# A change to a kernel

A Trainium2 kernel in raw Bass. Each change is traced through the code before it is run; then its result is given, and at the end why.

## The inputs

From the reference program:

~~~python
D_MODEL = 1024
BATCH = 1
SEQ = 256
DEPTH = 2
CHUNK = 64
Q_BLOCK = 128
A_HEADS = 8
A_HEAD_DIM = 64
A_WIDTH = A_HEADS * A_HEAD_DIM
IDX_HEADS = 8
IDX_DIM = 64
TOPK_MAX = 256
B_HEADS = 8
B_Q_LORA = 384
B_KV_LORA = 256
B_NOPE = 64
B_ROPE = 32
B_QK = B_NOPE + B_ROPE
B_V = 64
B_WIDTH = B_HEADS * B_V
ROPE_BASE = 10000.0
REL_BUCKETS = 32
REL_MAX_DIST = 128
D_FF = 2816
CONV_W = 3
EPS = 1e-6
IN_SIZES = (A_WIDTH, A_WIDTH, A_WIDTH,
            IDX_HEADS * IDX_DIM, IDX_DIM, IDX_HEADS,
            B_Q_LORA, B_KV_LORA, B_ROPE,
            D_MODEL, D_MODEL)
IN_COLS = 3 * A_WIDTH + IDX_HEADS * IDX_DIM + IDX_DIM + IDX_HEADS + B_Q_LORA + B_KV_LORA + B_ROPE + 2 * D_MODEL
DEPTH_2 = 1
CTX_LEN = 256
GRID_W = 64
H_A = 4
DK_A = 128
DV_A = 128
C_A = H_A * DV_A
SHORT_CONV = 5
H_B = 8
N_B = 64
C_B = H_B * N_B
LORA_W = 64
LORA_A = 64
LORA_G = 128
A_COLS = 4 * C_A + 4 * H_A
B_COLS = 3 * C_B + 2 * LORA_W + 2 * LORA_A + LORA_G
N_GROUPS = 4
EXPERTS_PER_GROUP = 8
def setup_inputs(seed=0):
    out = dict(first_inputs(seed))
    for name, value in second_inputs(seed + 1).items():
        if name != "x":
            out[name + "_2"] = value
    return out
def setup_inputs(seed=0):
    import zlib
    import numpy as np
    out = dict(_drawn_inputs(seed))
    spreads = {}
    factors = {'rel_bias': 2.832,
     'a_q_norm': 8.0,
     'a_k_norm': 6.389,
     'b_cq_norm': 8.0,
     'b_ckv_norm': 7.262,
     'b_q_norm': 8.0,
     'b_k_norm': 8.0,
     'b_gate': 8.0,
     'conv_b': 3.935,
     'c_ctx_2': 23.728,
     'ada_b_2': 6.837,
     'norm_mix_g_2': 5.797,
     'norm_ffn_g_2': 23.212,
     'gdn_a_log_2': 4.444,
     'gdn_onorm_g_2': 49.494,
     'rwkv_w2_2': 36.0,
     'rwkv_a0_2': 8.0,
     'rwkv_a2_2': 3.142,
     'rwkv_k_k_2': 53.176,
     'rwkv_k_a_2': 6.174,
     'rwkv_lnx_g_2': 64.0,
     'rwkv_lnx_b_2': 200.0,
     'router_grp_b_2': 200.0,
     'router_exp_b_2': 64.0,
     'ctx_2': 8.0,
     'rwkv_w0_2': 8.0}
    for name, (base, spread) in spreads.items():
        noise = np.random.default_rng([zlib.crc32(name.encode()), seed]).standard_normal(out[name].shape)
        drawn = base * np.exp(spread * noise) if base else spread * noise
        out[name] = __import__('jax').numpy.asarray(drawn.astype(out[name].dtype))
    for name, factor in factors.items():
        out[name] = (out[name] * factor).astype(out[name].dtype)
    return out
~~~

## The kernel

This version passes the check below. Parts that the changes do not touch are left out, as marked.

~~~python
import math
from contextlib import ExitStack
from itertools import chain, zip_longest
import concourse.bass as bass
import numpy as np
from concourse import mybir
ALU = mybir.AluOpType
ACT_F = mybir.ActivationFunctionType
AX = mybir.AxisListType.X
F32 = mybir.dt.float32
U8 = mybir.dt.uint8
P = 128
# ... lines 13 to 21 left out
ROPE = 32
# ... lines 23 to 35 left out
RH = 8
N_EXP = 32
CH = 64
# ... lines 39 to 56 left out
def offsets(parts):
    out, at = {}, 0
# ... lines 59 to 61 left out
    out["all"] = at
    return out
COL = offsets([(f"{n}{l}", w) for l in range(DEPTH) for n, w in (
    ("mix", KD), ("ffn", KD), ("aq", 1), ("ak", 1), ("cq", 3), ("ckv", 2), ("bq", 1), ("bk", 1),
    ("conv", 4 * 2 * FT))] + [("ada_b", 48), ("c", KD), ("cc", KD), ("mix2", KD), ("ffn2", KD), ("gconv", 60)])
ROW = offsets([("mu", B_COLS), ("w0", 1024), ("a0", 1024), ("k_k", 512), ("k_a", 512), ("r_k", 512),
               ("lnx_g", 512), ("lnx_b", 512), ("a_log", 8), ("dt", 8), ("onorm", 128), ("rb", 36), ("fin", D)])
K1 = offsets([("ident", P), ("cos", TT * 16), ("sin", TT * 16), ("hidden", TT * S), ("bucket", 2 * S - 1), ("flip", P)])
# ... lines 70 to 76 stand in the diff
def kept_row(n):
    return 4 * (n % 8) + 64 * (n // 8 % 2)
def constants():
    k1 = np.zeros((P, K1["all"]), np.float32)
    k1[:, K1["ident"]:K1["ident"] + P] = np.eye(P)
    k1[:, K1["flip"]:K1["flip"] + P] = np.eye(P)[::-1]
    half = ROPE // 2
    inv = np.float32(10000.0) ** (-np.arange(half, dtype=np.float32) / np.float32(half))
    ang = np.arange(S, dtype=np.float32)[:, None] * inv[None, :]
    for m in range(TT):
        k1[:, K1["cos"] + m * 16:K1["cos"] + m * 16 + 16] = np.cos(ang[m * P:(m + 1) * P])
        k1[:, K1["sin"] + m * 16:K1["sin"] + m * 16 + 16] = np.sin(ang[m * P:(m + 1) * P])
        tq = m * P + np.arange(P)
        ok = (np.arange(S)[None, :] // 64) <= (tq // 64)[:, None]
        k1[:, K1["hidden"] + m * S:K1["hidden"] + (m + 1) * S] = np.where(ok, 0.0, HIDDEN)
    rel = np.arange(-(S - 1), S)
# ... lines 93 to 96 left out
    k1[bucket, K1["bucket"] + np.arange(2 * S - 1)] = 1.0
    k2a = np.zeros((P, K2A["all"]), np.float32)
    k2 = np.zeros((P, K2["all"]), np.float32)
    s, t = np.arange(P)[:, None], np.arange(P)[None, :]
    i, j = np.arange(P)[:, None] % CH, np.arange(CH)[None, :]
    def put_a(name, a):
        k2a[:, K2A[name]:K2A[name] + a.shape[1]] = a
    def put(name, a):
        k2[:, K2[name]:K2[name] + a.shape[1]] = a
    put_a("shift", 0.5 * (np.abs(s - t) == 1) - 1.0 * (s == t))
    put_a("shift_n", 0.5 * ((s == 0) & (t == P - 1)))
    put_a("shift_p", 0.5 * ((s == P - 1) & (t == 0)))
    put("reset16", np.broadcast_to(1.0 * (np.arange(T2 * P) % 16 != 0), (P, T2 * P)))
    put("reset4", np.broadcast_to(1.0 * (np.arange(T2 * P // 16) % 4 != 0), (P, T2 * P // 16)))
    for d in range(2):
        before = (s < t) if d == 0 else (s > t)
        same = s // CH == t // CH
# ... lines 114 to 116 left out
        put_a(f"cum{d}", 1.0 * incl - 1.0 * (early & same))
        put_a(f"cumx{d}", 1.0 * (before & same) - 1.0 * (early & same))
# ... lines 119 to 123 left out
        put_a(f"col3{d}", c3)
        near = (i < j) if d == 0 else (i > j)
        far = (i > j) if d == 0 else (i < j)
        put_a(f"strictT{d}", 1.0 * near)
        put_a(f"nstrictT{d}", -1.0 * near)
        put_a(f"inclT{d}", 1.0 * (near | (i == j)))
# ... lines 130 to 136 stand in the diff
    k3[:, K3["earlier"]:K3["earlier"] + P] = 1.0 * (s < t)
    k3[:, K3["iota"]:K3["iota"] + 512] = np.arange(512.0)
    k3[:, K3["slot"]:K3["slot"] + 1] = s
    k3[:, K3["skip"]:K3["skip"] + 8] = -1e6 * (s != kept_row(np.arange(8)))
    k3[:, K3["spare"]:K3["spare"] + 20] = np.where(s == kept_row(np.arange(20)), 2.0 * S + np.arange(20) % 16, 1e6)
    k3[:, K3["index"]:K3["index"] + 8] = np.arange(8.0)
    k3[:, K3["ones"]:K3["ones"] + P] = 1.0
    return k1, np.concatenate([k2a, k2, k3], 1)
# ... lines 145 to 148 left out
        self.bank = 0
# ... lines 150 to 152 left out
    def __init__(self, base, at=0):
        self.base, self.at = base, at
# ... lines 155 to 167 left out
def build(nc, stream, experts_in, experts_out, cols, rows, k1, k2, lora, x_in, ctx_in, rel_bias, out):
    sizes = slab_sizes()
    starts = np.concatenate([[0], np.cumsum(sizes)]).tolist()
    with ExitStack() as ctx:
# ... lines 172 to 178 left out
        cc = sb("columns", [P, COL["all"]])
# ... lines 180 to 183 left out
        bank = [pair[i // 2][:, i % 2, :] for i in range(8)]
# ... lines 185 to 211 left out
        def program(PE=None, DVE=None, ACT=None, POOL=None, SP=None):
# ... lines 213 to 262 left out
            def load_expert(g, mark=None):
# ... lines 264 to 266 left out
                full = expert_full[slot_of[g]] if w < N_EXP else extra_full[3 * ((w - N_EXP) // 2) + g % 3]
                slot = expert_slots[slot_of[g]]
                if w < N_EXP:
                    if SP:
                        if mark:
                            SP.wait_ge(done[mark[0]], mark[1])
                        if g % 3 < 2:
                            e = w + g % 3
                            SP.dma_start(slot, experts_in[P * e:P * e + P, :]).then_inc(full, 16)
                        else:
                            SP.dma_start(slot.rearrange("p (a b) -> p a b", a=2),
                                         experts_out[P * w:P * w + 2 * P, :].rearrange("(a p) b -> p a b", a=2))\
                                .then_inc(full, 16)
                elif POOL:
                    POOL.wait_ge(done[mark[0]], mark[1])
                    at = w - N_EXP
                    if g % 3 < 2:
                        row_ = bass.IndirectOffsetOnAxis(ap=rows_i[:, at + g % 3:at + g % 3 + 1], axis=0)
                        POOL.indirect_dma_start(out=slot, out_offset=None, in_=experts_in, in_offset=row_,
                                                bounds_check=N_EXP * P - 1, oob_is_err=False).then_inc(full, 16)
                    else:
                        for j in range(2):
                            row_ = bass.IndirectOffsetOnAxis(ap=rows_i[:, at + j:at + j + 1], axis=0)
                            POOL.indirect_dma_start(out=slot[:, 2 * D * j:2 * D * j + 2 * D], out_offset=None,
                                                    in_=experts_out, in_offset=row_,
                                                    bounds_check=N_EXP * P - 1, oob_is_err=False).then_inc(full, 16)
# ... lines 293 to 344 left out
            copy_act = lambda dst, src: nc.scalar.activation(dst, src, ACT_F.Copy)
            in_columns = lambda a: a.rearrange("p h n -> p (h n)")
            turn_blocks = lambda dst, src: nc.vector.transpose(in_columns(dst), in_columns(src))
            def pe_after(fn, *marks):
                if PE:
                    for who, n in marks:
                        PE.wait_ge(done[who], n)
                    fn().then_inc(pe_done, 1)
                c.pe += 1
                return "pe", c.pe
            def dve_after(fn, *marks):
                if DVE:
                    for who, n in marks:
                        DVE.wait_ge(done[who], n)
                    fn().then_inc(dve_done, 1)
                c.dve += 1
                return "dve", c.dve
            def act_after(fn, *marks):
                if ACT:
                    for who, n in marks:
                        ACT.wait_ge(done[who], n)
                    fn().then_inc(act_done, 1)
                c.act += 1
                return "act", c.act
            def pool_after(fn, *marks):
                if POOL:
                    for who, n in marks:
                        POOL.wait_ge(done[who], n)
                    fn().then_inc(pool_done, 1)
                c.pool += 1
                return "pool", c.pool
# ... lines 376 to 421 left out
            kc2 = get(3240)
# ... lines 423 to 437 left out
            def k2a(name, n=P, at=0):
                return kc2[:, K2A[name] + at:K2A[name] + at + n]
# ... lines 440 to 466 left out
            def modulation_products(j, b):
                g, part = divmod(j, 4)
# ... lines 469 to 505 left out
            def context_rows(mark):
                if SP:
                    SP.wait_ge(done[mark[0]], mark[1])
                    SP.dma_start(ctx_sb, ctx_in.rearrange("b (m p) d -> p (b m) d", p=P)).then_inc(ctx_full, 16)
                    SP.dma_start(kc2[:, 0:K2A["all"]], k2[:, 0:K2A["all"]]).then_inc(block2_full, 16)
# ... lines 511 to 1134 left out
            def project(T, s, w):
# ... lines 1136 to 1146 left out
                if b % 2:
                    part_mark[T, s] = out_act(b, lambda: copy_act(o, v), p)
                else:
                    part_mark[T, s] = out_dve(b, lambda: nc.vector.tensor_copy(o, v), p)
            def shift(s, seqs=(0, 1)):
                at = PARTS[s][0]
                for seq in seqs:
                    n = used_columns(s, seq)
                    both = []
                    for i in range(2):
# ... lines 1157 to 1159 left out
                        def products():
                            mm(bank[b][:, 0:n], k2a("shift"), bc[:, 2 * seq + i, at:at + n], start=True, stop=False)
                            return mm(bank[b][:, 0:n], k2a("shift_n" if i == 0 else "shift_p"),
# ... lines 1163 to 1205 left out
            chainmem = [get(4, RH, CH) for _ in range(2)]
# ... lines 1207 to 1211 left out
            rbs, rks, avs = [[get(RH, CH) for _ in range(2)] for _ in range(3)]
# ... lines 1213 to 1224 left out
            y = after_mu(TT, RH, CH)
            products_room = [pool_room, after_mu(512)]
            dcols = [[small(4, 3) for _ in range(2)] for _ in range(2)]
            bonus, bonus_add, rsk, stat = small(TT, RH), small(2, RH), small(T2, RH), small(4, RH)
# ... lines 1229 to 1244 left out
            for T in range(T2):
# ... lines 1246 to 1254 left out
                def low_out():
                    last = copy_act(flat(loT[:, T, :, :]), bank[b][:, 0:2 * P])
                    return copy_act(gT[:, T - 2, :], bank[b][:, 2 * P:3 * P]) if T >= 2 else last
# ... lines 1258 to 1271 left out
                    project(T, 2, w2)
                    if T == 3:
                        close_slab()
                    yield
                yield from shift(2)
            all4 = lambda a: a.unsqueeze(1).to_broadcast([P, 4, P])
# ... lines 1278 to 1283 stand in the diff
            def chain_unit(n, d):
                seq, step = divmod(n, 2)
                par, late = n % 2, seq == 1
                T = 2 * seq + (step if d == 0 else 1 - step)
                pr = pair[d]
                by_head = pr.rearrange("p g (i w n) -> p (g i) w n", i=4, w=2)
                by_chunk = pr.rearrange("p c (i w n) -> p c i w n", i=4, w=2)
                full = [pr[:, b, :].rearrange("p (h n) -> p h n", n=CH) for b in range(2)]
                X, Xt, Mt, Y, N0, Wt, U = Xs[d], Xts[d], Mts[d], Ys[d], N0s[d], Wts[d], Us[d]
                rb, rk, av, st, ak = rbs[d], rks[d], avs[d], states[d], Ys[d]
# ... lines 1294 to 1296 left out
                head_of = lambda q: 2 * (q % 4) + q // 4
                mask = lambda name: by8(k2a(f"{name}{d}", CH))
                ready, before = prepared[n, d], step_end.get((n - 1, d), (shifted[0], shifted[2]))
                first = 0 if d == 0 else 1
                def by_position(w, A, B):
                    for i in range(4):
                        for g, c_ in QUADS:
# ... lines 1304 to 1314 stand in the diff
                p = pe_after(key_products, *ready, *before)
                def key_masks():
                    last = tt(ak, by_head[:, :, 0, :], mask("strictT"), ALU.mult)
                    return tt(rk, by_head[:, :, 1, :], mask("inclT"), ALU.mult) if late else last
                m_keys = dve_after(key_masks, p)
                yield
                def turned_products():
                    last = by_position(0, bT, aT)
                    return by_position(1, bT, rT) if late else last
                p = pe_after(turned_products, m_keys)
                def turned_masks():
                    link(tt(Mt, by_head[:, :, 0, :], mask("nstrictT"), ALU.mult))
                    link(tt(Mt, Mt, by8(eye), ALU.add))
                    link(tt(Xt, Mt, mask("lv0T"), ALU.mult))
                    last = turn_blocks(X, Xt)
                    return tt(rb, by_head[:, :, 1, :], mask("inclT"), ALU.mult) if late else last
# ... lines 1331 to 1356 stand in the diff
                    for i in range(4):
                        for c_, g in QUADS:
                            q = 4 * g + i
                            last = mm(by_chunk[half[g], c_, i, 0, :], aa[half[c_], head_of(q), :], Xt[half[c_], q, :],
                                      start=True, stop=True)
                    return last
                p_wt = pe_after(keys_turned, m_xt)
                m_wt = act_after(lambda: copy_act(Wt, by_chunk[:, :, :, 0, :]), p_wt)
                yield
                moved = pr[:, 1, :].rearrange("p (w i n) -> p w i n", w=2, i=4)[:, 0, :, :]
                def state_values(c_):
                    for i in range(4):
                        for g in range(2):
                            h = 2 * i + g
                            last = mm(moved[half[g], i, :], kd[half[c_], h, :], v[half[c_], h, :], start=(i == 0), stop=False)
                    return last
                def values():
                    for q in range(RH):
                        for c_ in range(2):
                            mm(full[0][half[c_], q, :], Xt[half[c_], q, :], av[half[c_], head_of(q), :],
# ... lines 1377 to 1380 left out
                for c_ in (first, 1 - first):
                    hc = half[c_]
                    def correct(g):
                        for i in range(4):
                            last = mm(full[0][hc, 4 * g + i, :], Wt[half[g], c_, i, :], N0[half[g], c_, i, :],
# ... lines 1386 to 1390 left out
                    m_u = dve_after(lambda: nc.vector.tensor_copy(U[hc, :, :], full[0][hc, :, :]), p)
                    yield
                    def move():
                        if c_ != first:
                            state_values(c_)
                        for i in range(4):
                            for g in range(2):
                                last = mm(moved[half[g], i, :], bb[hc, 2 * i + g, :], U[hc, 4 * g + i, :],
# ... lines 1399 to 1409 left out
                if late:
                    def outputs():
                        for i in range(4):
                            for g in range(2):
                                q = 4 * g + i
                                for c_ in range(2):
                                    mm(by_head[half[c_], q, 0, :], rb[half[c_], q, :], U[half[c_], q, :],
                                       start=(i == 0), stop=False)
                                for c_ in range(2):
                                    last = mm(by_head[half[c_], q, 0, :], rk[half[c_], q, :], v[half[c_], head_of(q), :],
# ... lines 1420 to 1423 left out
                    def state_outputs():
                        for i in range(4):
                            for g, c_ in QUADS:
                                last = mm(by_head[half[c_], 4 * g + i, 0, :], rT[half[g], i, half[c_]],
                                          N0[half[g], c_, i, :], start=False, stop=(i == 3))
# ... lines 1429 to 1431 left out
                    o = by_head[:, :, 0, :].rearrange("p (g i) n -> p g i n", g=2)
                    if step == 0:
# ... lines 1434 to 1439 left out
            def prep_unit(n, d):
                seq, step = divmod(n, 2)
                par, late = n % 2, seq == 1
                T = 2 * seq + (step if d == 0 else 1 - step)
# ... lines 1444 to 1447 left out
                lo = half[d]
                room, free = prep_end.get(d, prep_start), step_end.get((n - 2, d), ())
# ... lines 1450 to 1454 left out
                p = pe_after(low_rank, *room)
                def unit_keys():
                    link(nc.gpsimd.tensor_tensor(kk, k, row("k_k"), ALU.mult))
                    return nc.gpsimd.tensor_tensor(heads(kk), heads(kk), rsk[:, T, :].unsqueeze(2).to_broadcast([P, RH, CH]),
                                                   ALU.mult)
                g_kk = pool_after(unit_keys, *room)
# ... lines 1461 to 1473 left out
                def running():
                    mm(b0[:, :], k2a(f"cum{d}"), lw, start=True, stop=True)
                    for i in range(4):
                        last = mm(b1[:, 3 * i:3 * i + 3], lw[:, P * i:P * i + P], k2a(f"col3{d}", 3), start=True, stop=True)
# ... lines 1478 to 1486 left out
                if late:
# ... lines 1488 to 1491 left out
                    g_bonus = (pool_after(bonus_fn, m_keys),)
# ... lines 1493 to 1503 left out
                p = pe_after(lambda: mm(b1[:, :], k2a(f"cumx{d}"), lw, start=True, stop=True), a_en)
# ... lines 1505 to 1527 left out
                a_at = act_after(lambda: copy_act(flat(aTs[par][d]), b1[:, :]), p)
                m_rt = ()
                if late:
                    m_rt = (act_after(lambda: copy_act(flat(rTs[par][d]), b0[:, :]), p),)
# ... lines 1532 to 1534 left out
                if late:
                    def bonus_sum():
                        if step == 0:
# ... lines 1538 to 1546 left out
                a_bt = act_after(lambda: copy_act(bTs[d], b0[:, :].rearrange("p (a b) -> p a b", a=4)), p, *used)
# ... lines 1548 to 1559 left out
            ntail = ROW["all"] - nrow
# ... lines 1561 to 1565 left out
            k2_again = Vk.rearrange("p a b c -> p (a b c)")[:, 0:K2["all"]]
# ... lines 1567 to 1573 left out
            rooms = [mid(6, RH, CH) for _ in range(3)]
# ... lines 1575 to 1591 left out
            if SP:
                for d in range(2):
                    SP.wait_ge(pe_done, step_end[2, d][0][1])
                SP.dma_start(rt_, rows[0:1, roff + nrow:roff + ROW["all"]].to_broadcast([P, ntail])).then_inc(tail_full, 16)
# ... lines 1596 to 1600 left out
                SP.dma_start(k2_again, k2[:, K2A["all"]:K2A["all"] + K2["all"]]).then_inc(tail_full, 16)
# ... lines 1602 to 1606 left out
            def finish_tile(m):
# ... lines 1608 to 1610 left out
                room = (lws[0], kks[0])[m]
# ... lines 1612 to 1632 left out
                m_y = dve_after(finish_y, a_std, p)
# ... lines 1634 to 1640 left out
                def columns_out():
                    for i in range(4):
                        o = ybT[:, i, :].rearrange("p (r w) -> p w r", w=64)[:, 32 * m:32 * m + 32, :]
                        last = copy_act(o, bk_[:, P * i:P * i + P].rearrange("p (w r) -> p w r", r=4))
# ... lines 1645 to 1653 left out
            def project(j, w):
                nonlocal zz_mark
                i, b = CONV_ORDER[j], CONV_BANKS[j % 3]
                def products():
                    for n, (k, part) in enumerate(K_BACK):
                        if j == 0:
                            PE.wait_ge(u_back[part], 32 if part == 0 else 16)
# ... lines 1661 to 1670 left out
                if i < 12:
                    f = first_token(i) // S
                    out_of[i] = act_after(lambda: copy_act(
                        raw[:, i, f:2, 2:S + 2], bank[b][:, f * S:2 * S].rearrange("p (a b) -> p a b", b=S)), p, *rwkv_end)
                else:
                    out_of[i] = act_after(lambda: nc.scalar.activation(zz[:, i - 12, :], bank[b][:, :], ACT_F.Silu), p)
                    z4 = zz[:, i - 12, :].rearrange("p (h n) -> p h n", h=4)
                    zz_mark = pool_after(lambda: nc.gpsimd.tensor_tensor(z4, z4, tail("onorm", P).unsqueeze(1).to_broadcast([P, 4, P]),
                                                               ALU.mult), out_of[i])
            def taps(i):
# ... lines 1681 to 1691 left out
                def smooth():
                    here = slice(first_token(i), T2 * P)
# ... lines 1694 to 1719 left out
            def inverse_root(at):
                first = first_token(at) // P
                part = rs[:, first:T2, at:at + 4]
                m = dve_after(lambda: nc.vector.tensor_scalar(
                    part, bank[2 if at else 1][:, 8 * first:8 * T2].rearrange("p (t n) -> p t n", n=8)[:, :, at:at + 4], EPS, None, ALU.add),
                    summed[at + 3])
                a = act_after(lambda: nc.scalar.activation(part, part, ACT_F.Sqrt), m)
                yield
                yield dve_after(lambda: nc.vector.reciprocal(part, part), a)
            def gates():
# ... lines 1730 to 1769 left out
                for d, o in enumerate((bk4, bk5)):
                    p = pe_after(lambda: turn_rows(o, gt, d), m_gt)
                    turned.append(act_after(lambda: copy_act(gcr[0:4, d, :], o[0:4, :]), p))
                def running(d):
                    n, nb = T2 * P, T2 * P // 16
                    reset, reset_b = k2n("reset16", n)[0:4, :], k2n("reset4", nb)[0:4, :]
                    way = slice(None, None, 1 if d == 0 else -1)
# ... lines 1777 to 1783 left out
                    here, prev = (slice(1, 4), slice(0, 3)) if d == 0 else (slice(0, 3), slice(1, 4))
# ... lines 1785 to 1837 left out
                for d, o in enumerate((bk4, bk5)):
                    p = pe_after(lambda: turn_rows(o, bk, d), m_order)
                    gates_end.append(act_after(lambda: copy_act(btr[0:4, d, :], o[0:4, :]), p))
# ... lines 1841 to 1859 left out
                nc.gpsimd.memset(one_col, 1.0)
                for d in range(2):
                    last = nc.gpsimd.memset(Ss[d][0].rearrange("p b c -> p (b c)"), 0.0)
                return last
            pads = pool_after(pad_columns, *rwkv_end)
            if POOL:
                POOL.wait_ge(tail_full, 32)
            together([convolve()] + [finish_tile(m) for m in range(TT)] + [gates()], [])
            conv_end = [smoothed[11], *[finished[m] for m in range(TT)]]
# ... lines 1869 to 1877 stand in the diff
                return slice(P * T + CH * c_, P * T + CH * c_ + CH)
            def in_chunks(o, A, B):
                for q in range(RH):
                    for c_ in range(2):
                        last = mm(o[half[c_], q, :], A[half[c_], q, :], B[half[c_], q, :], start=True, stop=True)
                return last
            turned_tile, ready, z_done, oy_mark, stream_free, read_mark = {}, {}, {}, {}, {}, {}
            def turn_tiles():
# ... lines 1886 to 1888 left out
                for T in range(T2):
                    tk = slice(P * T, P * T + P)
# ... lines 1891 to 1898 left out
                    a_v = act_after(lambda: copy_act(cv[:, 8:12, tk], four(bv)), p)
# ... lines 1900 to 1903 left out
            beta_made, decayed = {}, {}
# ... lines 1905 to 1908 left out
            def spread_rows(units, *into):
                for q, d, h, T in units:
                    for o, src in into:
                        for c_ in range(2):
                            last = mm(o[half[c_], q, :], ident[0:4, h:h + 1].to_broadcast([4, CH]),
                                      src[0:4, d, tokens(T, c_)], start=True, stop=True)
                return last
            def differences(n, E, sums):
                link(tt(E, sums, wide64(gc_of[:, n, :, :]), ALU.subtract))
                return tt(eight(E), eight(E), both_ways("inclT"), ALU.mult)
            def decays_ahead(n):
                B = bank[2 * (n % 2) + 1].rearrange("p (q n) -> p q n", n=CH)
                X, Y, EB, E = [rooms[n][:, i, :, :] for i in (0, 3, 4, 5)]
# ... lines 1922 to 1925 left out
                p = pe_after(lambda: spread_rows(units_of(n), (B, gcr)), *beta_made[n - 2], *conv_end)
                def scaled_masks():
                    nc.gpsimd.tensor_tensor(eight(Y), both_ways("strictT"), unit_rk(n), ALU.mult)
                    return nc.gpsimd.tensor_tensor(eight(X), both_ways("inclT"), unit_rk(n), ALU.mult)
                g_masks = pool_after(scaled_masks, p, *conv_end)
                yield
                m_diff = dve_after(lambda: differences(n, E, B), p)
                a_exp = act_after(lambda: nc.scalar.activation(E, E, ACT_F.Exp), m_diff)
                yield
                p = pe_after(lambda: spread_rows(units_of(n), (B, btr)), m_diff)
                yield
                m_beta = dve_after(lambda: tt(EB, E, B, ALU.mult), a_exp, p)
                g_strict = pool_after(lambda: nc.gpsimd.tensor_tensor(eight(EB), eight(EB), eight(Y), ALU.mult),
                                      m_beta, g_masks)
                m_incl = dve_after(lambda: tt(eight(E), eight(E), eight(X), ALU.mult), m_beta, g_masks)
                decayed[n] = (m_diff, m_incl, g_strict)
            def inverse(n):
                late = n >= 2
# ... lines 1944 to 1949 stand in the diff
                    g_masks = pool_after(lambda: nc.gpsimd.tensor_tensor(eight(Y), both_ways("strictT"), unit_rk(n), ALU.mult),
                                         p, *conv_end)
                    m_diff = dve_after(lambda: differences(n, E, A), p)
                    yield
                    a_exp = act_after(lambda: nc.scalar.activation(E, E, ACT_F.Exp), m_diff)
                    m_beta = dve_after(lambda: tt(EB, E, B, ALU.mult), a_exp, p)
                    beta_made[n] = (m_diff, m_beta)
                else:
                    while n not in decayed:
                        yield
                    m_diff, m_beta, g_masks = decayed[n]
                def products():
                    for q, d, h, T in units:
                        for c_ in range(2):
                            k_ = cv[:, 4 + h, tokens(T, c_)]
                            last = mm(A[half[c_], q, :], k_, k_, start=True, stop=True)
                    if late:
                        for q, d, h, T in units:
                            for c_ in range(2):
                                last = mm(B[half[c_], q, :], cv[:, 4 + h, tokens(T, c_)], cv[:, h, tokens(T, c_)],
                                          start=True, stop=True)
                    return last
                p = pe_after(products, m_diff, *([m_beta] if late else []), *conv_end, *stream_free.get(n - 2, ()))
# ... lines 1973 to 1978 stand in the diff
                    last = tt(eight(Xt), eight(Mt), both_ways("lv0T"), ALU.mult)
                    link(last)
                    return turn_blocks(X, Xt)
                m_turned = dve_after(turned_system, p, g_strict)
                if late:
# ... lines 1984 to 2003 stand in the diff
                m_scaled = dve_after(scaled, p)
                yield
                while any(tile_of(n, d) not in turned_tile for d in range(2)):
                    yield
                def keys_turned():
                    for q, d, h, T in units:
                        for c_ in range(2):
                            last = mm((A, B)[c_][:, q, :], kt[half[c_], T, h, :], EB[half[c_], q, :], start=True, stop=True)
                    return last
                p = pe_after(keys_turned, m_scaled, *[mk for d in range(2) for mk in turned_tile[tile_of(n, d)]])
                def negated():
                    nc.scalar.activation(X, A, ACT_F.Copy, scale=-1.0)
                    return nc.scalar.activation(Mt, B, ACT_F.Copy, scale=-1.0)
# ... lines 2017 to 2021 left out
            def recur(n, d):
                late, T = n >= 2, tile_of(n, d)
                tk = slice(P * T, P * T + P)
                Vb, Sb = [bank[4 + 2 * d + i].rearrange("p (h n) -> p h n", h=4) for i in range(2)]
                Wt, XtB, QKt = rooms[n][:, 0:2, :, :], rooms[n][:, 3, :, :], rooms[n][:, 5, :, :]
                U = rooms[n][:, 3:5, :, :].rearrange("p d q n -> p d (q n)")[:, d, :].rearrange("p (h n) -> p h n", h=4)
# ... lines 2028 to 2030 left out
                def values():
                    for h in range(4):
                        for c_ in range(2):
                            last = mm(Vb[half[c_], h, :], XtB[half[c_], 4 * d + h, :], cv[half[c_], 8 + h, tk],
# ... lines 2035 to 2039 left out
                kept = []
                for ci, c_ in enumerate(order):
                    k, hc = 2 * n + ci, half[c_]
                    S_, Sn = Ss[d][k % 4], Ss[d][(k + 1) % 4]
                    more = k < 7
                    if more:
                        ge = gend[:, (2 * T + d) * 2 + c_, :].unsqueeze(2).to_broadcast([P, 4, P])
                        g_faded = pool_after(lambda: nc.gpsimd.tensor_tensor(Sn, S_, ge, ALU.mult), state_mark[k, d])
# ... lines 2048 to 2053 left out
                    if more:
                        ke = kend_of[hc, n, d, :].unsqueeze(2).to_broadcast([CH, 4, P])
                        m_v = dve_after(lambda: tt(Vk[hc, d, :, :], Vb[hc, :, :], ke, ALU.mult), p)
                    if late:
                        kept.append(act_after(lambda: copy_act(U[hc, :, :], Vb[hc, :, :]), p, z_done[n, 0], z_done[n, 1],
                                              *([m_v] if more else [])))
                    if more:
# ... lines 2061 to 2068 left out
                read_mark[d] = kept
                if late:
                    Ob = bank[2 * (n % 2) + d].rearrange("p (h n) -> p h n", h=4)
                    o_ = oy[:, T - 2, :, :]
                    def inner():
                        for h in range(4):
                            for c_ in range(2):
                                last = mm(Ob[half[c_], h, :], QKt[half[c_], 4 * d + h, :], U[half[c_], h, :],
                                          start=True, stop=True)
                        return last
                    p = pe_after(inner, *kept, *stream_free[n])
# ... lines 2080 to 2084 left out
                    def outer():
                        for h in range(4):
                            for ci, c_ in enumerate(order):
                                last = mm(Ob[half[c_], h, :], cv[:, h, tokens(T, c_)], Ss[d][(2 * n + ci) % 4][:, h, :],
# ... lines 2089 to 2106 left out
            kc3 = get(K3["all"])
# ... lines 2108 to 2113 left out
            if SP:
                for who, n in gdn_end:
                    SP.wait_ge(done[who], n)
                SP.dma_start(kc3, k2[:, K2A["all"] + K2["all"]:]).then_inc(k3_full, 16)
# ... lines 2118 to 2136 left out
            def output_norm(m):
# ... lines 2138 to 2161 left out
                act_after(lambda: copy_act(yaT[:, :, P * m:P * m + P], bank[m][:, :].rearrange("p (i n) -> p i n", i=4)), p)
# ... lines 2163 to 2555 left out
            def expert_outputs(i):
                hT, Y, ob = hTs[i % 2], Ys[i % 2], 2 + 2 * (i % 2)
# ... lines 2558 to 2637 left out
            def last_rows(m):
# ... lines 2639 to 2648 left out
                m_x = dve_after(add_experts)
# ... lines 2650 to 2655 left out
                m_x = dve_after(add_late, m_x, late_sums[m])
# ... lines 2657 to 2692 left out
def pack(i):
# ... lines 2694 to 2699 left out
    for l in range(DEPTH):
# ... lines 2701 to 2703 left out
        part = lambda j: ada[2 * (j % 4):2 * (j % 4) + 2, :, j // 4].transpose(1, 0, 2).reshape(P, -1)
# ... lines 2705 to 2767 left out
~~~

## The check

Each version is built for the chip and then run in the instruction-level simulator with its race detector on. The run must end, and the outputs must be finite and agree with the reference within bounds. A version can fail by a data race, a semaphore race, a deadlock, NaN or inf, wrong values, a read of memory that it has not written, or a refusal by the build. The simulator fills memory that was never written with NaN and refuses most reads of bytes that still belong to an earlier tile.

## Change 1, to the kernel above

~~~diff
--- before.py
+++ after.py
@@ -70,7 +70,8 @@
 K2A = offsets([("shift", P), ("shift_n", P), ("shift_p", P), ("eye", CH)]
               + [(f"{n}{d}", w) for d in range(2) for n, w in (
                   ("cum", P), ("cumx", P), ("col3", 3), ("strictT", CH), ("nstrictT", CH), ("inclT", CH),
-                  ("lv0T", CH), ("lv1", CH), ("lv2", CH), ("lv3", CH), ("lv4", CH), ("lv5", CH))])
+                  ("lv0T", CH), ("lv1", CH // 2), ("lv2", CH // 2), ("lv3", CH // 2), ("lv4", CH // 2), ("lv5", CH // 2))]
+              + [("room", 5 * CH)])
 K2 = offsets([("reset16", T2 * P), ("reset4", T2 * P // 16), ("last0", P), ("last1", P)])
 K3 = offsets([("earlier", P), ("iota", 512), ("slot", 1), ("skip", 8), ("spare", 20), ("index", 8), ("ones", P)])
 NEXP_SLOT = 8
@@ -130,7 +131,8 @@
         part = lambda b: (i // b != j // b) & (i // (2 * b) == j // (2 * b))
         put_a(f"lv0T{d}", 1.0 * (i == j) - 1.0 * (part(1) & near))
         for level in range(1, LEVELS):
-            put_a(f"lv{level}{d}", 1.0 * (i == j) - 1.0 * (part(2 ** level) & far))
+            changed = np.arange(CH) // 2 ** level % 2 == d
+            put_a(f"lv{level}{d}", (1.0 * (i == j) - 1.0 * (part(2 ** level) & far))[:, changed])
         put(f"last{d}", 1.0 * ((s % CH == (CH - 1 if d == 0 else 0)) & same))
     put_a("eye", 1.0 * (i == j))
     k3 = np.zeros((P, K3["all"]), np.float32)
@@ -1278,6 +1280,7 @@
             half = [slice(0, CH), slice(CH, P)]
             QUADS = ((0, 0), (1, 1), (0, 1), (1, 0))
             by8 = lambda a: a.unsqueeze(1).to_broadcast([P, RH, CH])
+            by8_half = lambda a: a.unsqueeze(1).to_broadcast([P, RH, CH // 2])
             eye = k2a("eye", CH)
             exp_scale = math.exp(-0.5)
             keys_used, step_end, prepared, y_mark = {}, {}, {}, {}
@@ -1304,11 +1307,41 @@
                             last = mm(by_head[half[c_], 4 * g + i, w, :], A[half[g], i, half[c_]], B[half[g], i, half[c_]],
                                       start=True, stop=True)
                     return last
-                def in_chunk(o, A, B):
-                    for q in range(RH):
-                        for c_ in range(2):
-                            last = mm(o[half[c_], q, :], A[half[c_], q, :], B[half[c_], q, :], start=True, stop=True)
-                    return last
+                H2 = CH // 2
+                made, kept = slice(H2 * d, H2 * d + H2), slice(H2 * (1 - d), H2 * (1 - d) + H2)
+                apart = lambda a, level: a.rearrange("p q (n w b) -> p q n w b", w=2, b=2 ** level)[:, :, :, d, :]
+                rows_of = lambda a, level: a.rearrange("p q (n b) -> p q n b", b=2 ** level)
+                across = lambda q, c_: c_ if q < 4 else 1 - c_
+                def system_products(level):
+                    X_ = apart(X, level)
+                    for i in range(4):
+                        for q in (i, 4 + i):
+                            for c_ in range(2):
+                                last = mm(by_head[half[across(q, c_)], q, 0, 0:H2], Mt[half[c_], q, :], X_[half[c_], q, :, :],
+                                          start=True, stop=True)
+                    return last
+                def inverse_products():
+                    for i in range(4):
+                        for q in (i, 4 + i):
+                            for c_ in range(2):
+                                o = half[across(q, c_)]
+                                last = mm(by_head[o, q, 0, 0:H2], Xt[half[c_], q, :], Y[half[c_], q, made],
+                                          start=True, stop=True)
+                    return last
+                def turned_inverse():
+                    for i in range(4):
+                        for q in (i, 4 + i):
+                            for c_ in range(2):
+                                o = half[across(q, c_)]
+                                last = mm(by_head[o, q, 0, :], Y[half[c_], q, :], Xt[half[c_], q, :], start=True, stop=True)
+                    return last
+                def turn_across():
+                    for c_ in range(2):
+                        last = turn_blocks(Xt[half[1 - c_], 4:8, :], X[half[c_], 4:8, :])
+                    return last
+                def turn_inverse():
+                    turn_blocks(Xt[:, 0:4, :], X[:, 0:4, :])
+                    return turn_across()
                 def key_products():
                     last = by_position(0, kT, aT)
                     return by_position(1, kT, rT) if late else last
@@ -1331,26 +1364,31 @@
                 keys_used[n, d] = p
                 m_x = dve_after(turned_masks, p)
                 yield
+                m_xt = dve_after(turn_across, m_x)
                 def key_values():
                     for q in range(RH):
                         h = head_of(q)
                         for c_ in range(2):
-                            last = mm(full[1][half[c_], h, :], ak[half[c_], q, :], v[half[c_], h, :], start=True, stop=True)
-                    return last
-                p_av = pe_after(key_values, m_x)
-                m_av = act_after(lambda: copy_act(av, full[1]), p_av)
-                m_xt = m_av
+                            mm(by_head[half[c_], h, 1, :], ak[half[c_], q, :], v[half[c_], h, :], start=True, stop=True)
+                def first_products():
+                    key_values()
+                    return system_products(1)
                 for level in range(1, LEVELS):
-                    p = pe_after(lambda: in_chunk(full[0], Mt, X), m_x)
-                    m_y = dve_after(lambda: tt(Y, full[0], by8(k2a(f"lv{level}{d}", CH)), ALU.mult), p)
+                    p = pe_after(first_products if level == 1 else lambda: system_products(level), m_x)
+                    m_y = dve_after(lambda: tt(rows_of(Y[:, :, made], level), rows_of(by_head[:, :, 0, 0:H2], level),
+                                               rows_of(by8_half(k2a(f"lv{level}{d}", H2)), level), ALU.mult), p)
+                    if level == 1:
+                        m_av = act_after(lambda: copy_act(av, by_head[:, :, 1, :]), p)
+                        g_kept = pool_after(lambda: nc.gpsimd.tensor_copy(Y[:, :, kept], by8_half(eye[:, kept])), p)
                     yield
+                    more = (m_av,) if level == 1 else ()
                     if level < LEVELS - 1:
-                        p = pe_after(lambda: in_chunk(full[0], Xt, Y), m_y, m_xt)
-                        m_x = act_after(lambda: copy_act(X, full[0]), p)
-                        m_xt = dve_after(lambda: turn_blocks(Xt, X), m_x)
+                        p = pe_after(inverse_products, m_y, m_xt, *more)
+                        m_x = act_after(lambda: copy_act(apart(X, level), rows_of(by_head[:, :, 0, 0:H2], level)), p)
+                        m_xt = dve_after(turn_inverse, m_x)
                     else:
-                        p = pe_after(lambda: in_chunk(full[1], Y, Xt), m_y, m_xt)
-                        m_xt = act_after(lambda: copy_act(Xt, full[1]), p)
+                        p = pe_after(turned_inverse, m_y, m_xt, g_kept)
+                        m_xt = act_after(lambda: copy_act(Xt, by_head[:, :, 0, :]), p)
                     yield
                 m_n0 = dve_after(lambda: tt(N0[:, first, :, :], st, dcol[:, :, 0:1].to_broadcast([P, 4, CH]), ALU.mult), p)
                 def keys_turned():
@@ -1869,9 +1907,9 @@
             by_d = kc2[:, K2A["cum0"]:K2A["all"]].rearrange("p (d n) -> p d n", d=2)
             eight = lambda a: a.rearrange("p (d h) n -> p d h n", d=2)
             wide64 = lambda a: a.rearrange("p d h -> p (d h)").unsqueeze(2).to_broadcast([P, RH, CH])
-            def both_ways(name):
+            def both_ways(name, n=CH):
                 at = K2A[f"{name}0"] - K2A["cum0"]
-                return by_d[:, :, at:at + CH].unsqueeze(2).to_broadcast([P, 2, 4, CH])
+                return by_d[:, :, at:at + n].unsqueeze(2).to_broadcast([P, 2, 4, n])
             def tile_of(n, d):
                 return 2 * (n // 2) + (n % 2 if d == 0 else 1 - n % 2)
             def tokens(T, c_):
@@ -1944,6 +1982,26 @@
                 A, B = [bank[2 * (n % 2) + i].rearrange("p (q n) -> p q n", n=CH) for i in range(2)]
                 X, Mt, Xt, Y, EB, E = [rooms[n][:, i, :, :] for i in range(6)]
                 units = units_of(n)
+                H2 = CH // 2
+                flat_room = rooms[n].rearrange("p i q n -> p (i q n)")
+                def directions(i, step):
+                    at = RH * CH * i
+                    return flat_room[:, at:at + 2 * (4 * CH + step)].rearrange("p (d m) -> p d m", d=2)[:, :, 0:4 * CH]
+                made = directions(3, H2).rearrange("p d (h w b) -> p d h w b", w=2, b=H2)[:, :, :, 0, :]
+                def system_products(level):
+                    b = 2 ** level
+                    for q in range(RH):
+                        for c_ in range(2):
+                            x_ = X[half[c_], q, :].rearrange("p (r w b) -> p r w b", w=2, b=b)[:, :, q // 4, :]
+                            last = mm(A[half[c_], q, 0:H2], Mt[half[c_], q, :], x_, start=True, stop=True)
+                    return last
+                def inverse_products():
+                    for q in range(RH):
+                        for c_ in range(2):
+                            at = H2 * (q // 4)
+                            last = mm(A[half[c_], q, 0:H2], Xt[half[c_], q, :], Y[half[c_], q, at:at + H2],
+                                      start=True, stop=True)
+                    return last
                 if not late:
                     p = pe_after(lambda: spread_rows(units, (A, gcr), (B, btr)),
                                  *gates_end, *[finished[m] for m in range(TT)], out_of[CONV_ORDER[11]])
@@ -1973,6 +2031,12 @@
                 g_strict = g_masks if late else pool_after(
                     lambda: nc.gpsimd.tensor_tensor(eight(EB), eight(EB), eight(Y), ALU.mult), m_beta, g_masks)
                 yield
+                def kept_columns():
+                    for d in range(2):
+                        at = H2 * (1 - d)
+                        last = nc.gpsimd.tensor_copy(eight(Y)[:, d, :, at:at + H2],
+                                                     eye[:, at:at + H2].unsqueeze(1).to_broadcast([P, 4, H2]))
+                    return last
                 def turned_system():
                     link(tt(Mt, A, EB, ALU.mult))
                     link(tt(Mt, Mt, eye.unsqueeze(1).to_broadcast([P, RH, CH]), ALU.add))
@@ -1984,20 +2048,27 @@
                     dve_after(lambda: tt(E, B, E, ALU.mult), p)
                 yield
                 a_x = a_xt = m_turned
+                g_kept = pool_after(kept_columns, m_turned)
                 for level in range(1, LEVELS):
                     if level > 1:
                         yield
-                    p = pe_after(lambda: in_chunks(A, Mt, X), a_x, m_turned)
-                    m_y = dve_after(lambda: tt(eight(Y), eight(A), both_ways(f"lv{level}"), ALU.mult), p)
+                    p = pe_after(lambda: system_products(level), a_x, m_turned)
+                    m_y = dve_after(lambda: tt(made, eight(A)[:, :, :, 0:H2], both_ways(f"lv{level}", H2), ALU.mult), p)
                     yield
                     if level < LEVELS - 1:
-                        p = pe_after(lambda: in_chunks(A, Xt, Y), m_y, a_xt)
-                        a_x = act_after(lambda: copy_act(X, A), p)
+                        p = pe_after(inverse_products, m_y, a_xt)
+                        def changed_out():
+                            for d in range(2):
+                                b = 2 ** level
+                                x_ = eight(X)[:, d, :, :].rearrange("p h (r w b) -> p h r w b", w=2, b=b)[:, :, :, d, :]
+                                last = copy_act(x_, eight(A)[:, d, :, 0:H2].rearrange("p h (r b) -> p h r b", b=b))
+                            return last
+                        a_x = act_after(changed_out, p)
                         a_xt = dve_after(lambda: turn_blocks(Xt, X), a_x)
                     else:
                         while n + 2 in (2, 3) and n + 2 not in decayed:
                             yield
-                        p = pe_after(lambda: in_chunks(B, Y, Xt), m_y, a_xt, *decayed.get(n + 2, ()))
+                        p = pe_after(lambda: in_chunks(B, Y, Xt), m_y, a_xt, g_kept, *decayed.get(n + 2, ()))
                 def scaled():
                     link(tt(Y, B, wide64(beta_of[:, n, :, :]), ALU.mult))
                     return tt(EB, Y, wide64(egc_of[:, n, :, :]), ALU.mult)
~~~

### Trace

1. Hunks in order.
 - K2A: `lv1`..`lv5` shrink from 64 to 32 columns per direction, and `("room", 5 * CH)` is appended at the end.
 - `constants`: each lv mask keeps only its `changed` columns.
 - `by8_half` is new.
 - `chain_unit`: half-width products into `by_head[..., 0, 0:32]` of `pair[d]`, halves crossed for q >= 4, `turn_across`, `turn_inverse`, key values moved to `by_head[..., 1, :]`, and a Pool copy into `Y[:, :, kept]`.
 - `both_ways` gains `n`; `by_d` is context.
 - `inverse`: half-width products in A, a strided `made`, a Pool `kept_columns`, and `changed_out`.

2. Table size. The five masks lose 5*32*2 = 320 columns and `room` adds 320. The total stays at 384 + 64 + 1670 = 2118, inside `get(3240)`, so the DMA slices ending at `K2A["all"]` keep their size. `room` is zeros from `np.zeros`, so it is written.

3. Mask columns. For d=0, level 1, `changed` is j//2%2 == 0, giving 32 columns. `apart(X, level)` picks w=d of blocks of 2, the same columns in the same order. At level 5, b=32 and one block is selected, again 32 columns. The order agrees.

4. Do the crossed halves meet? `system_products` sends q=5, chunk 0 to partitions 64-127, so Y for q=5 holds chunk 0 in the upper half. `turn_across` puts `X[half[c_], 4:8]` into `Xt[half[1 - c_], 4:8]`, so Xt is crossed too. `inverse_products` reads both on one half and writes the other, which returns chunk 0 to the lower half. `turned_inverse` does the same. The first `m_xt` waits on `m_x`, and PE waits on `m_xt`. The algebra agrees.

5. Y shares storage with `ak` (`Ys[d]`). `key_values` reads `ak` inside `first_products`, before its increment. Both `m_y` and `g_kept` wait on that p. They write disjoint columns, `made` and `kept`. The full Y is read only by `turned_inverse`, which waits on `m_y` and `g_kept`. Pool touches SBUF only. These accesses are ordered.

6. PSUM readers at level 1. `by_head = pr.rearrange("p g (i w n) -> p (g i) w n", i=4, w=2)` puts q 0-3 in bank 0 of the pair and q 4-7 in bank 1. Within a bank, w=0 and w=1 alternate every 64 columns. Both w slices therefore lie in both banks.
 - DVE: `m_y` reads `by_head[:, :, 0, 0:H2]`, waiting on p.
 - ACT: `m_av = act_after(lambda: copy_act(av, by_head[:, :, 1, :]), p)`, waiting on the same p.

 Is either ordered after the other? `m_y` does not name `m_av`, and `m_av` does not name `m_y`. Both engines are released by one PE increment and stream all 128 partitions of both banks.

7. The old code kept them apart: key values were in `full[1]` (bank 1) for ACT, and the level product in `full[0]` (bank 0) for DVE. The Trainium skill's PSUM page says a ScalarE read and a VectorE read of one bank and quadrant collide even at disjoint columns, with an error and wrong data. The kernel guards such a pair in `recur`: `m_v` reads `Vb` on DVE, and the ACT copy of `Vb` takes `*([m_v] if more else [])`. No data of that copy depends on `Vk`. In the new lines no such wait exists, and `more = (m_av,)` only guards the later PE write. This is an unordered bank conflict from unit n=0 in each direction.

8. Later levels: ACT's X copy follows PE's p, which follows `m_y`; `turn_inverse` reads SBUF. One PSUM reader at a time remains there. `copy_act(Xt, ...)` at the end is followed by `m_n0`, whose operands `st` and `dcol` are not seen to be PSUM.

9. `by_d` in the second part: `kc2[:, K2A["cum0"]:K2A["all"]]` split with d=2 has a stride of 1670/2 = 835. Direction 1 now begins after 128+128+3+64*4+5*32 = 675 columns. `both_ways("strictT")` for d=1 reads at 259+835 = 1094, which is column 419 of direction 1: the tail of `inclT1` and the head of `lv0T1`. `both_ways("lv1", 32)` for d=1 reads 515+835 = 1350, the start of `room`, which is zeros. All five level masks for d=1 are zeros (lv5 ends at 1510, inside `room`, which ends at 1670).

10. Consequence of step 9: Y's made columns and X's changed columns become zero for the reverse direction, and the strict, inclusive and level-0 masks are wrong. The numbers are wrong on every schedule. `differences` also multiplies by a wrong inclusive mask before Exp, so some exponents turn positive. Overflow depends on gate sizes not shown.

11. `made` in `inverse`: base 3*512 = 1536, d step 4*64+32 = 288, head step 64. For d=1 it starts at 1824 = 1536+256+32, column 32 of q=4, which is right. The flat slice ends at 1536+576 = 2112, inside six planes of 512. `kept_columns` waits on `m_turned`, after the reads of Y by `g_strict`, and `g_kept` is awaited by the final product. It is ordered.

12. Weighing. Two faults stand. The misplaced direction-1 masks give wrong values with certainty, but only in the gated-delta part, seen when outputs are compared. The unordered ACT and DVE reads of the same two banks arise earlier, in the first chain unit, and a detector that counts bank conflicts stops there. The guard in `recur` suggests such read pairs are counted. The forecast is a bank conflict first, with wrong values as the alternative should paired reads be let through.

Verdict before the run: it fails with a data race (chance of passing: 2 in 100).

### Result

The version failed with a data race.

~~~text
PsumBankConflict: PSUM bank conflict (core 0): PE WRITE(pair0) and the earlier PE WRITE(pair0) both use PSUM bank 1, partitions 64-95, and nothing orders them: the earlier instruction is PE instruction #2375 and engine PE is only synchronized with PE instructions through #2339. PSUM collision: two Tensor Engine matmuls from different row tiles (stationary operands at SBUF partitions 64 and 0, tiling mode 64x64) write the same PSUM bank quadrant (partitions 64-127 and 64-127) without ordering. The PE array runs different row tiles of one tiling mode concurrently; on trn2 this is NRT error 1004 (PSUM_COLLISION) at 4 or more fp32 columns per matmul and silently wrong sums at 1-2 columns.
Prior Instruction I-6624 :  PE Matmult out=[dt.float32@pair0_set+66496:[[1024, 64], [1, 64]]] in=[dt.float32@arena_set+2604152:[[40512, 64], [1, 64]], dt.float32@arena_set+2618872:[[40512, 64], [1, 64]]] start_tensor_calc=True stop_tensor_calc=True tile_size=(64, 64) tile_position=(64, 64) 
Current Instruction I-6627 :  PE Matmult out=[dt.float32@pair0_set+66048:[[1024, 64], [1, 32]]] in=[dt.float32@arena_set+24376:[[40512, 64], [4, 16], [1, 2]], dt.float32@arena_set+25400:[[40512, 64], [1, 64]]] start_tensor_calc=True stop_tensor_calc=True tile_size=(64, 64) tile_position=(0, 64) 
~~~

## Trying a fix

I-6624 is the last `key_values` product: h=7, w=1 of bank 1, stationary `ak` at partition 64, output partitions 64-127. I-6627 is the q=4, chunk 0 product of `system_products(1)`: stationary `Mt` at partition 0, crossed by `across` into the same bank quadrants. `first_products` issues both with no wait between, so two row tiles meet. The repair needs a PE completion wait there; crossing the key values instead would misplace `av` for `values`. Two further slips need mending. `m_y` (DVE) and `m_av` (ACT) read both banks unordered, steps 6-7. `by_d` includes `room`, so its direction stride is 1670/2 = 835 while a direction holds 259 + 4*64 + 5*32 = 675 columns, step 9; it must end at `K2A["room"]`.

~~~diff
--- before.py
+++ after.py
@@ -1370,14 +1370,13 @@
                         h = head_of(q)
                         for c_ in range(2):
-                            mm(by_head[half[c_], h, 1, :], ak[half[c_], q, :], v[half[c_], h, :], start=True, stop=True)
-                def first_products():
-                    key_values()
-                    return system_products(1)
+                            last = mm(by_head[half[c_], h, 1, :], ak[half[c_], q, :], v[half[c_], h, :], start=True, stop=True)
+                    return last
+                p_av = pe_after(key_values, m_x)
                 for level in range(1, LEVELS):
-                    p = pe_after(first_products if level == 1 else lambda: system_products(level), m_x)
+                    p = pe_after(lambda: system_products(level), p_av if level == 1 else m_x)
                     m_y = dve_after(lambda: tt(rows_of(Y[:, :, made], level), rows_of(by_head[:, :, 0, 0:H2], level),
                                                rows_of(by8_half(k2a(f"lv{level}{d}", H2)), level), ALU.mult), p)
                     if level == 1:
-                        m_av = act_after(lambda: copy_act(av, by_head[:, :, 1, :]), p)
+                        m_av = act_after(lambda: copy_act(av, by_head[:, :, 1, :]), p, m_y)
                         g_kept = pool_after(lambda: nc.gpsimd.tensor_copy(Y[:, :, kept], by8_half(eye[:, kept])), p)
                     yield
@@ -1905,5 +1904,5 @@
             together([convolve()] + [finish_tile(m) for m in range(TT)] + [gates()], [])
             conv_end = [smoothed[11], *[finished[m] for m in range(TT)]]
-            by_d = kc2[:, K2A["cum0"]:K2A["all"]].rearrange("p (d n) -> p d n", d=2)
+            by_d = kc2[:, K2A["cum0"]:K2A["room"]].rearrange("p (d n) -> p d n", d=2)
             eight = lambda a: a.rearrange("p (d h) n -> p d h n", d=2)
             wide64 = lambda a: a.rearrange("p d h -> p (d h)").unsqueeze(2).to_broadcast([P, RH, CH])
~~~

The wait on `p_av` completes every key product before a crossed product enters bank 1; the later rounds already wait on an engine that read the previous result. ACT now reads after DVE, and the next PE write waits on `m_av`. Ending `by_d` at `room` gives 1350/2 = 675, the true stride. One more PE mark per unit is carried by the counters, and no wait forms a cycle. Left-out lines and the untested inverse are the remaining risk. Chance of passing: 84 in 100.

The patched version passed the check.

The run confirms that the whole patch passes; it was not run on a chip. The row-tile fault is cured by order, with the crossing and half-width products kept. Given up are the overlap of the key products with level 1's products, bank 0's included, where the row tiles already agreed, and that of the DVE and ACT reads. The read order and the `by_d` bound were not tested alone. The printed code shows no further place to mend.

## Why change 1 failed

The deciding rule is in the message and on the Trainium skill's PSUM page: two row tiles of one tiling mode that write one bank and quadrant with nothing to order them can collide, with error 1004 at 4 or more fp32 columns, and software has to order such writes, so the fault is real on a chip too. In the first kernel `key_values` wrote `full[1]` and the level-1 product that followed it wrote `full[0]`, both uncrossed, so the two never met in one bank.

The trace in hindsight. The forecast of a data race came true by a wrong cause: steps 6 and 7 blame ACT and DVE reads, the message two PE writes. Step 4 checked the crossing's algebra but never compared row tiles with `key_values`. Step 12 rightly puts the reads before the gated-delta part, but it is false in "Two faults stand" and in saying that a detector stops at the reads: the PE pair is a third fault, and both reads wait on the p that follows it, so the PE pair is met first. Its use of the `recur` guard was a guess.

The read pair is a real second fault by the skill page, but no run reached it. The patched version lacks it, since `m_av` now waits on `m_y`. Step 9's misplaced masks recount correctly, and the patched version lacks them too. No run showed wrong values from them.

To carry over. When a change writes matmul results to the other partition half, list for each PSUM bank and quadrant the row tile (start partition of the stationary operand) of every matmul that writes it, including different products issued in one PE block without a wait.
